# A change to a kernel

A Trainium2 kernel in raw Bass. Each change is traced through the code before it is run; then its result is given, and at the end why.

## The inputs

From the reference program:

~~~python
D_MODEL = 2048
BATCH = 1
SEQ = 512
DEPTH = 1
Q_BLOCK = 128
HEAD_WIDTH = 128
MLA_HEADS = (D_MODEL // 2) // HEAD_WIDTH
MLA_NOPE_DIM = 128
MLA_ROPE_DIM = 64
MLA_V_DIM = 128
MLA_QK_DIM = MLA_NOPE_DIM + MLA_ROPE_DIM
MLA_Q_RANK = 768
MLA_KV_RANK = 512
MLA_WIDTH = MLA_HEADS * MLA_V_DIM
FOX_HEADS = (D_MODEL // 2) // HEAD_WIDTH
FOX_HEAD_DIM = HEAD_WIDTH
FOX_WIDTH = FOX_HEADS * FOX_HEAD_DIM
D_MIX = MLA_WIDTH + FOX_WIDTH
ROPE_THETA = 10000.0
NORM_EPS = 1e-6
IN_SPLITS = (MLA_Q_RANK, MLA_KV_RANK, MLA_ROPE_DIM, MLA_WIDTH,
             FOX_WIDTH, FOX_WIDTH, FOX_WIDTH, FOX_HEADS, FOX_WIDTH)
D_IN = (MLA_Q_RANK + MLA_KV_RANK + MLA_ROPE_DIM + MLA_WIDTH
        + 4 * FOX_WIDTH + FOX_HEADS)
D_MIX_2 = D_MODEL
RMS_EPS = 1e-6
NEG_INF = -1e30
TINY = 1e-30
WIDTH_A = D_MIX_2 // 2
HEAD_DIM_A = 128
N_HEADS_A = WIDTH_A // HEAD_DIM_A
N_KV_A = 2
GROUP_A = N_HEADS_A // N_KV_A
KV_A = N_KV_A * HEAD_DIM_A
CMP_BLOCK = 32
CMP_STRIDE = 16
CMP_HIDDEN = 256
def setup_inputs(seed=0):
    out = dict(first_inputs(seed))
    for name, value in second_inputs(seed + 1).items():
        if name != "x":
            out[name + "_2"] = value
    return out
def setup_inputs(seed=0):
    import zlib
    import numpy as np
    out = dict(_drawn_inputs(seed))
    spreads = {}
    factors = {'g_q_latent': 8.0,
     'g_kv_latent': 7.053,
     'g_post': 4.019,
     'cmp_k_w1_2': 3.95,
     'cmp_k_w2_2': 3.97,
     'cmp_k_pos_2': 8.0,
     'cmp_v_pos_2': 6.965,
     'sinks_2': 27.795,
     'norm_g_2': 8.0,
     'final_g_2': 32.801}
    for name, (base, spread) in spreads.items():
        noise = np.random.default_rng([zlib.crc32(name.encode()), seed]).standard_normal(out[name].shape)
        drawn = base * np.exp(spread * noise) if base else spread * noise
        out[name] = __import__('jax').numpy.asarray(drawn.astype(out[name].dtype))
    for name, factor in factors.items():
        out[name] = (out[name] * factor).astype(out[name].dtype)
    return out
~~~

## The kernel

This version passes the check below. Parts that the changes do not touch are left out, as marked.

~~~python
import math
from contextlib import ExitStack
import concourse.bass as bass
from concourse import mybir
import numpy as np
F32 = mybir.dt.float32
F32R = mybir.dt.float32r
BF16 = mybir.dt.bfloat16
I32 = mybir.dt.int32
ALU = mybir.AluOpType
ACT = mybir.ActivationFunctionType
AX = mybir.AxisListType
S = 512
P = 128
# ... lines 15 to 23 left out
SLOTS = 4
# ... lines 25 to 32 left out
U_CMPIN = U_OUT1 + 32
U_KV = U_CMPIN + 8
U_GA = U_KV + 16
U_W1 = U_GA + 2
U_Q0 = U_W1 + 16
U_W2 = U_Q0 + 2
U_A = U_W2 + 3
U_KVB = U_A + 4 * (NHEAD - 1)
# ... lines 41 to 48 stand in the diff
N_MLA = N_G6 + 2
N_OUT1 = N_MLA + 28
N_CMPIN = N_OUT1 + 16
N_KV = N_CMPIN + 4
N_GA = N_KV + 8
N_A = N_GA + 1
N_KVB = N_A + 16
# ... lines 56 to 58 left out
ROW = [0, 128, 384, 768]
COL = [0, 512, 896, 1152]
CAUSAL = 1280
WROW = [0, 128, 384, 640]
WCOL = [0, 256, 512, 768]
BANDED = 896
# ... lines 65 to 71 left out
FIRST_BANK = {2: 0, 3: 1, 4: 2}
SC_FOX, SC_MLA, SC_A, SC_B = 128 ** -0.5, 192 ** -0.5, 128 ** -0.5, 64 ** -0.5
class At:
    def __init__(self, base, lap=0, per=0):
        self.base, self.lap, self.per = base, lap, per
    def __call__(self, more=0):
        return self.base + more + self.lap * self.per if self.per else self.base + more
    def on(self, more):
        return At(self.base + more, self.lap, self.per)
    def slot(self):
        assert self.per % SLOTS == 0
        return self.base % SLOTS
    def round(self):
        r = self.base // SLOTS
        return r + self.lap * (self.per // SLOTS) if self.per else r
# ... lines 87 to 90 left out
def _build(nc, d, ctx):
    base = -(-nc.sbuf_base // 32) * 32
    arena = nc.sbuf_usable_end - base
    at = {"next": base}
    def place(name, shape, dtype=F32, offset=None):
        size = int(np.prod(shape[1:])) * (2 if dtype == BF16 else 4)
        if offset is None:
            offset = at["next"]
            at["next"] = offset + -(-size // 32) * 32
        at[name] = offset
        assert offset + size <= base + arena, (name, offset + size - base - arena)
        return nc.alloc_sbuf_tensor_at(name, shape, dtype, offset=offset)
    raw = [place(f"raw{s}", [P, 1024]) for s in range(SLOTS)]
    wh = [place(f"wh{s}", [P, 1024], F32R) for s in range(SLOTS)]
    wl = [place(f"wl{s}", [P, 1024], F32R) for s in range(SLOTS)]
    xh = place("xh", [P, KT, S], F32R)
    xl = place("xl", [P, KT, S], F32R)
    o = place("o", [P, KT, S])
    rb = place("rb", [P, S])
    y = place("y", [P, S])
    yv = place("yv", [P, S])
    e_t = place("e_t", [P, S])
    gate = place("gate", [P, S])
# ... lines 114 to 128 left out
    stage = at["next"]
    acc = place("acc", [P, S], offset=at["prob"])
    sq = [place("sq0", [P, S], offset=at["prob"] + 2048), place("sq1", [P, S], offset=at["prob"] + 4096)]
    nrm = place("nrm", [P, S], offset=at["ptl"])
    nrt = place("nrt", [P, S], offset=at["ptl"] + 2048)
    def pair(name, shape, offset=None):
        size = 4 * int(np.prod(shape[1:]))
        if offset is None:
            offset = at["next"]
            at["next"] = offset + 2 * size
        return (place(name + "_h", shape, F32R, offset), place(name + "_l", shape, F32R, offset + size))
    cos_t = place("cos_t", [P, S])
# ... lines 141 to 146 stand in the diff
    selr = place("selr", [P, P], F32R)
    sel = place("sel", [P, NHEAD, P], offset=at["o"])
    trif = place("trif", [P, S], offset=at["o"] + 8192)
    tri = place("tri", [P, S], F32R, offset=at["o"] + 10240)
    cum = place("cum", [P, S], F32R, offset=at["o"] + 12288)
    lf = pair("lf", [P, NQ, P], offset=at["pth"])
    zf = place("zf", [P, 3, 32], offset=at["prob"])
    ang = [e_t, y, gate]
    posi = place("posi", [P, S], I32, offset=at["yv"])
    lat = place("lat", [P, QR_T + KV_T, S], offset=after_kr)
    at["next"] = after_kr
# ... lines 158 to 161 left out
    cosq, sinq = place("cosq", [P, S]), place("sinq", [P, S])
    rkv = place("rkv", [P, S], offset=at["prob"] + 5120)
    rq = place("rq", [P, S], offset=at["gate"])
    qb = pair("qb", [P, S], offset=at["xh"] + 12 * 2048)
    kb = pair("kb", [P, S], offset=at["xh"] + 14 * 2048)
    vb = (place("vb_h", [P, NQ, P], F32R, at["pth"] + 5120), place("vb_l", [P, NQ, P], F32R, at["ptl"] + 5120))
    xr1 = place("xr1", [P, 2, S], offset=at["y"])
    at["next"] = stage
# ... lines 170 to 174 left out
    kv0 = at["next"]
# ... lines 176 to 178 left out
    kvg = [group_kv(0, kv0), group_kv(1, at["o"] + 8 * 2048)]
    q2 = pair("q2", [P, S], offset=kv0 + 16384)
    pc = place("pc", [P, NQ, 32], offset=kv0 + 20480)
    pc3 = place("pc3", [P, NQ, 96], offset=kv0 + 20992)
    ptc = place("ptc", [96, S], F32R, at["yv"])
    cmp_in = [place("cmp_k", [P, 2, S], offset=at["gate"] + 12288), place("cmp_v", [P, 2, S], offset=at["gate"] + 8192)]
    blk = place("blk", [P, JB // 2, 64], offset=kv0 + 16384)
    blkp = [(place("blk_kh", [P, JB, 64], F32R, at["o"]), place("blk_kl", [P, JB, 64], F32R, at["gate"])),
            (place("blk_vh", [P, JB, 64], F32R, at["o"] + 8192), place("blk_vl", [P, JB, 64], F32R, at["gate"] + 12288))]
    hid = place("hid", [64, 2 * P], offset=at["o"])
    hide = place("hide", [64, 2 * P], offset=at["o"] + 1024)
    hidp = (place("hid_h", [P, 2, 2, 64], F32R, at["o"] + 2048),
            place("hid_l", [P, 2, 2, 64], F32R, at["o"] + 3072))
    vct = place("vct", [P, 2, 96], offset=kv0 + 20480)
    kbb = pair("kbb", [P, S], offset=kv0)
    vbz = (place("vbz_h", [P, 2, NQ, P], F32R, kv0 + 4096), place("vbz_l", [P, 2, NQ, P], F32R, kv0 + 8192))
    xr2 = [place("xr20", [P, S], offset=kv0), place("xr21", [P, S], offset=kv0 + 2048)]
# ... lines 196 to 205 left out
    sb = [bank(f"scores{i}") for i in range(4)]
    pj = [bank(f"strip{i}") for i in range(2)]
    po, px = bank("outputs"), bank("odds")
    def sem(name):
        return ctx.enter_context(nc.semaphore(name))
    raw_full = [sem(f"raw_full{s}") for s in range(SLOTS)]
    w_hi, w_lo, w_used = sem("w_hi"), sem("w_lo"), sem("w_used")
    cvec_in, consts_in, x_in = sem("cvec_in"), sem("consts_in"), [sem(f"x_in{i}") for i in range(9)]
    pos_in, tri_in, tab2_in = sem("pos_in"), sem("tri_in"), sem("tab2_in")
    x_hi, x_lo, sq_done, sq_used = sem("x_hi"), sem("x_lo"), sem("sq_done"), sem("sq_used")
    acc_ready, sum_done, ms_done, rs_done, rb_done = (sem("acc_ready"), sem("sum_done"), sem("ms_done"),
                                                      sem("rs_done"), sem("rb_done"))
    y_done, ev_act, r_done = sem("y_done"), sem("ev_act"), sem("r_done")
    vt_done = sem("vt_done")
    s_done, nm_done, p_exp, p_norm = sem("s_done"), sem("nm_done"), sem("p_exp"), sem("p_norm")
    pt_done, pt_hi, pt_lo, pv_done, o_done = (sem("pt_done"), sem("pt_hi"), sem("pt_lo"), sem("pv_done"),
                                              sem("o_done"))
    sc_done, pc_exp, pc_norm, ptc_done, ptc_hi, ptc_lo = (sem("sc_done"), sem("pc_exp"), sem("pc_norm"),
                                                          sem("ptc_done"), sem("ptc_hi"), sem("ptc_lo"))
    red, tab, lfs, lft, cumd, selc = sem("red"), sem("tab"), sem("lfs"), sem("lft"), sem("cumd"), sem("selc")
    krd, lat_act, cumh = sem("krd"), sem("lat_act"), sem("cumh")
    xn_in, xn_done, xn_out = sem("xn_in"), sem("xn_done"), sem("xn_out")
    xn_in2 = sem("xn_in2")
    xr1_in, x_added = sem("xr1_in"), [sem(f"x_added{i}") for i in range(4)]
# ... lines 230 to 235 stand in the diff
    block = ctx.enter_context(nc.Block())
    @block.sync
    def _(sp):
        sp.dma_start(cvec[:, :n], d["cvec"]).then_inc(cvec_in, 16)
        def x_part(i):
            tiles = slice(X_PARTS[i], X_PARTS[i + 1])
            sp.dma_start(o[:, tiles, :], d["xt"][:, tiles, :]).then_inc(x_in[i], 16)
# ... lines 243 to 280 left out
    def _(g):
        g.memset(nrt[:, :], 0.0).then_inc(warm, 1)
# ... lines 283 to 294 left out
        for j in range(2, KT):
# ... lines 296 to 298 left out
            g.dma_start(o[:, j, :], d["xt"][:, j, :], accum_op=ALU.add).then_inc(x_added[j % 4], 16)
# ... lines 300 to 306 left out
        g.wait_ge(r_done, N_KVB)
# ... lines 308 to 312 left out
        with g.Fori(0, KT // 2 - 1) as i:
            for j in range(2):
                g.wait_ge(y_done, N_OUT2 + 1 + j + i * 2)
# ... lines 316 to 319 left out
        for j in range(POOL_TILES):
            g.tensor_tensor(o[:, j, :], o[:, j, :], rb[:, :], ALU.mult).then_inc(fin_pool, 1)
    def three(pe, out, ah, al, bh, bl, first, last, shared=False):
        pe.matmul(out, ah, bh, start=first, stop=False, skip_group_check=shared)
        pe.matmul(out, ah, bl, start=False, stop=False, skip_group_check=shared)
        return pe.matmul(out, al, bh, start=False, stop=last, skip_group_check=shared)
    def unit(pe, u, tiles, out, first, last, operand=(xh, xl), ready=None, free=None):
        s = u.slot()
        pe.wait_ge(w_lo, u(1))
        if free is not None:
            pe.wait_ge(y_done, free)
        for i, (a, b) in enumerate(tiles):
            if ready is not None:
                pe.wait_ge(ready[0], ready[1] + b + 1)
            cols = slice(128 * a, 128 * a + 128)
            ins = three(pe, out, wh[s][:, cols], wl[s][:, cols], operand[0][:, b, :], operand[1][:, b, :],
                        first and i == 0, last and i == len(tiles) - 1)
        ins.then_inc(w_used, 1)
    def half(pe, u, n_at, h, free, ready=None, into=None):
        unit(pe, u, [(i, 8 * h + i) for i in range(8)], (into or pj[n_at % 2])[:, :], h == 0, h == 1,
             ready=ready, free=free if h == 0 else None)
    def scores(pe, a, terms, last_a=None):
        for t in range(NQ):
            keys = slice(0, P * (t + 1))
            mine = slice(P * t, P * t + P)
            out = sb[t][:, keys]
            for qq, kk in terms:
                three(pe, out, qq[0][:, mine], qq[1][:, mine], kk[0][:, keys], kk[1][:, keys], True, False)
            yield t, out, mine, keys
    def causal(pe, t, a):
        pe.matmul(sb[t][:, P * t:P * t + P], identb[:, :], maskd[:, :], start=False, stop=True).then_inc(s_done, 1)
    def pe_scores(pe, a, terms, forget=False, stacked=None, masks=NQ):
        for t, out, mine, keys in scores(pe, a, terms):
            if stacked is not None:
                pe.matmul(out, stacked[:, mine], kr[0][:, keys], start=False, stop=False)
                pe.matmul(out, stacked[:, mine], kr[1][:, keys], start=False, stop=False)
            if forget:
                pe.matmul(out, selr[:, :], cum[:, keys], start=False, stop=False)
            if t % masks == masks - 1:
                for done in range(t + 1 - masks, t + 1):
                    causal(pe, done, a)
    def pe_turn(pe, a):
        pe.wait_ge(p_norm, a + 1)
        for t in range(NQ):
            for w in range(t, NQ):
                ins = pe.transpose(sb[t][:, P * (w - t):P * (w - t) + P], prob[:, ROW[w] + P * t:ROW[w] + P * t + P],
                                   ident[:, :])
            ins.then_inc(pt_done, 1)
    def pe_out(pe, a, vv, first=True, last=True, outs_done=None):
        if first and outs_done is not None:
            pe.wait_ge(o_done, outs_done)
        for t in range(NQ):
            pe.wait_ge(pt_lo, 4 * a + t + 1)
            cols = slice(COL[t], COL[t] + S - P * t)
            ins = three(pe, po[:, P * t:S], vv[0][:, t, :], vv[1][:, t, :], pth[:, cols], ptl[:, cols],
                        first and t == 0, last and t == NQ - 1)
        if last:
            ins.then_inc(pv_done, 1)
    def pe_turn_v(pe, strip, into=px):
        pe.wait_ge(y_done, strip)
        pe.wait_ge(r_done, strip - 1)
        for t in range(NQ):
            ins = pe.transpose(into[:, P * t:P * t + P], yv[:, P * t:P * t + P], ident[:, :])
        ins.then_inc(vt_done, 1)
    def pe_together(pe, u, n_at, steps, count, order=NATURAL, strips=(0, 1)):
        for j in steps:
            pe.wait_ge(x_lo, count + j + 1)
            for s in strips:
# ... lines 388 to 390 left out
                if j == 0 and n_at + s >= 2:
                    pe.wait_ge(y_done, n_at + s - 1)
                cols = slice(P * (j % 8), P * (j % 8) + P)
                ins = three(pe, pj[(n_at + s) % 2][:, :], wh[at_.slot()][:, cols], wl[at_.slot()][:, cols],
                            xh[:, order[j], :], xl[:, order[j], :], j == 0, j == KT - 1)
                if j % 8 == 7:
                    ins.then_inc(w_used, 1)
    def pe_four(pe, u0, count, outs, summed, halved=False):
        for u in range(8):
# ... lines 400 to 404 left out
            for j, s in steps:
# ... lines 406 to 411 left out
                slot = (u0 + u) % SLOTS
                cols = slice(512 * (j % 2) + P * s, 512 * (j % 2) + P * s + P)
                ins = three(pe, outs[s][:, :], wh[slot][:, cols], wl[slot][:, cols], xh[:, j, :], xl[:, j, :],
                            j == 0, j == KT - 1)
                if j == KT - 1 and s < 3:
                    ins.then_inc(four_done, 1)
# ... lines 418 to 424 left out
    def pe_token_sums(pe, i, squared):
# ... lines 426 to 429 left out
        pe.wait_ge(ev_act, squared)
        for t in range(NQ):
            ins = pe.matmul(px[:, t:t + 1], e_t[:, P * t:P * t + P], ones[:, 0:1], start=False, stop=t == NQ - 1,
                            skip_group_check=True)
        ins.then_inc(sum_done, 1)
    def pe_spread(pe, k_, banks):
        for out in banks:
            pe.wait_ge(diag_done, NQ * (k_ + 1))
            pe.matmul(out[:, :], ones[:, :], gate[:, :], start=True, stop=True).then_inc(spread, 1)
    @block.tensor
    def _(pe):
        pe.wait_ge(warm, 1)
        for i in range(WARM_FIRST):
            pe.matmul(px[:, :], nrt[:, 0:P], nrt[:, :], start=True, stop=True)
        pe_four(pe, U_MISC, 0, sb, halved=True, summed=(0, 8))
        half(pe, At(U_FOX + 6), N_FOX + 3, 0, None)
        pe.wait_ge(lfs, 1)
        for t in range(NQ):
            ins = pe.transpose(px[:, P * t:P * t + P], yv[:, P * t:P * t + P], ident[:, :])
        ins.then_inc(lft, 1)
# ... lines 450 to 458 stand in the diff
                        ins = pe.matmul(px[:, P * t:S], lf[part][:, t, :], tri[:, 0:S - P * t],
# ... lines 460 to 466 stand in the diff
            for s in range(8):
                if s == 0:
                    pe.wait_ge(r_done, n_(-1))
                    pe.wait_ge(selc, h + 1)
                    pe_scores(pe, h, [(q, k)], forget=True)
                if s == 2:
                    pe_turn(pe, h)
# ... lines 474 to 478 left out
        with pe.Fori(0, NHEAD - 1) as h:
            fox(h, At(U_FOX + 8, h, 8), At(N_FOX + 4, h, 4), False)
# ... lines 481 to 490 left out
        half(pe, At(U_G6), N_G6, 0, N_G6 - 1)
        pe.wait_ge(ms_done, 2)
        pe_sum(pe, 2, sq[0])
        half(pe, At(U_G6 + 1), N_G6, 1, None)
        for s in range(2):
            half(pe, At(U_G6 + 2 + s), N_G6 + 1, s, None, into=po)
        def mla_unit(s, u, n_, first):
            which = [0, 1, 2, 3, 3, 4, 5, 6][s]
# ... lines 499 to 502 left out
                tiles = [(i, 3 * (s - 3) + i) for i in range(3)]
                f, l = s == 3, s == 4
            free = n_(which - 1) if which else n_(0)
            if first and which in FIRST_BANK:
                free = None
            if first and which == 0:
                free = n_(-2)
            if first and which == 5:
                free = n_(2)
            if first and which == 6:
                free = n_(1)
            into = sb[FIRST_BANK[which]] if first and which in FIRST_BANK else pj[which % 2]
            unit(pe, u.on(s), tiles, into[:, :], f, l, ready=(x_lo, KT) if first else None,
                 free=free if f else None)
        def pe_mla_scores(a, qq, kk, part):
            pe_scores(pe, a, [(qq, kk)], stacked=qr[part])
        def mla(p, u, n_, steps):
            a = A_MLA + 2 * p
            pe.wait_ge(r_done, n_(-3))
            pe_mla_scores(a, qa, ka, 0)
            if steps:
                mla_unit(0, u, n_, False)
# ... lines 525 to 538 left out
            pe.wait_ge(r_done, n_(-1))
# ... lines 540 to 551 left out
            else:
                pe_together(pe, U_OUT1, N_OUT1, range(11, 13), 2 * KT - 6, EARLY)
                pe.wait_ge(r_done, n_(0))
# ... lines 555 to 560 left out
        pe.wait_ge(y_done, n0(5))
# ... lines 562 to 571 left out
        for i in range(WARM_MID):
            pe.matmul(px[:, :], ones[:, :], gate[:, :], start=True, stop=True)
        pe_four(pe, U_CMPIN, 3 * KT - 6, sb, summed=(4, 7))
# ... lines 575 to 584 left out
        def turn_hidden(which):
            pe.wait_ge(gad, which + 1)
            for m in range(2):
                ins = pe.transpose(sb[2 + which][:, 64 * m:64 * m + 64], hid[:, P * m:P * m + P], ident[0:64, 0:64])
            ins.then_inc(hid_turned, 1)
        for which in range(2):
            pe.wait_ge(blk_lo, 2 * which + 2)
            for i in range(8):
                u = At(U_W1 + 8 * which + i)
                pe.wait_ge(w_lo, u(1))
                for a in range(4):
                    j = 4 * i + a
                    cols = slice(256 * a, 256 * a + 256)
                    ins = three(pe, sb[which][0:64, 0:256], blkp[which][0][:, j, :], blkp[which][1][:, j, :],
                                wh[u.slot()][:, cols], wl[u.slot()][:, cols], j == 0, j == JB - 1)
                ins.then_inc(w_used, 1)
                if which and i == 1:
# ... lines 602 to 608 left out
        pe.wait_ge(r_done, N_A)
        for which in range(2):
            for m in range(2):
                cols = slice(256 * which + 128 * m, 256 * which + 128 * m + 128)
                ins = three(pe, px[:, 64 * which:64 * which + 64], wh[u.slot()][:, cols], wl[u.slot()][:, cols],
                            hidp[0][:, which, m, :], hidp[1][:, which, m, :], m == 0, m == 1)
# ... lines 615 to 621 left out
        def a_head(h, g_, u, n_):
            kv = kvg[g_]
            a = A_A + 2 * h
            pe.wait_ge(r_done, n_(-1))
# ... lines 626 to 658 left out
        def b_scores(p):
            for t in range(NQ):
# ... lines 661 to 665 left out
                for i, (qi, ki) in enumerate(((0, 0), (0, 1), (1, 0))):
                    for hh in range(2):
                        r = slice(64 * hh, 64 * hh + 64)
                        pe.matmul(sb[2 * hh + t // 2][:, c0:c0 + w], q2[qi][r, mine], kbb[ki][r, keys],
                                  start=t % 2 == 0 and i == 0, stop=False, skip_group_check=True)
            for hh in range(2):
                for t in range(NQ):
                    c0 = WROW[t] - (384 if t >= 2 else 0)
                    out = sb[2 * hh + t // 2]
# ... lines 675 to 680 left out
        def b_pair(p, u, n_, steps):
            a = 2 * NHEAD + 16
            pe.wait_ge(r_done, n_(-1))
# ... lines 684 to 690 left out
            for hh in range(2):
                for t in range(NQ):
                    for w in range(t, min(t + 2, NQ)):
                        c0 = BANDED * hh + WROW[w] + (0 if w > t or t == 0 else P)
                        ins = pe.transpose(sb[2 * hh + t // 2][:, 256 * (t % 2) + P * (w - t):256 * (t % 2) + P * (w - t) + P],
# ... lines 696 to 705 left out
            for hh in range(2):
                for t in range(NQ):
                    w = P * (min(t + 2, NQ) - t)
                    cols = slice(BANDED * hh + WCOL[t], BANDED * hh + WCOL[t] + w)
                    ins = three(pe, po[:, P * t:P * t + w], vbz[0][:, hh, t, :], vbz[1][:, hh, t, :],
                                pth[:, cols], ptl[:, cols], hh == 0 and t == 0, hh == 1 and t == NQ - 1, True)
# ... lines 712 to 721 left out
        pe_spread(pe, 1, (po, sb[0]))
    def act_hi(a, u, cols=1024):
        s = u.slot()
        a.wait_ge(raw_full[s], (u.round() + 1) * 16)
        if u.per or u.base >= SLOTS:
            a.wait_ge(w_used, u(1 - SLOTS))
        a.activation(wh[s][:, :cols], raw[s][:, :cols], ACT.Copy).then_inc(w_hi, 1)
    def act_part(a, n_, dst, src):
        a.wait_ge(y_done, n_ + 1)
        a.activation(dst, src, ACT.Copy).then_inc(ev_act, 1)
    def act_part_v(a, turned, dst, src=px):
        a.wait_ge(vt_done, turned)
        a.activation(dst, src[:, :].rearrange("p (t d) -> p t d", t=NQ), ACT.Copy).then_inc(ev_act, 1)
    def act_gate(a, n_, src):
        a.wait_ge(y_done, n_ + 1)
        a.activation(e_t[:, :], src, ACT.Tanh, scale=0.5).then_inc(ev_act, 1)
    def act_exps(a, i, scale):
        a.wait_ge(nm_done, i + 1)
        for t in range(NQ):
            w = P * (t + 1)
            a.activation(prob[:, ROW[t]:ROW[t] + w], sb[t][:, 0:w], ACT.Exp, bias=nms[:, t:t + 1], scale=scale,
                         accum_out=lsum[:, t:t + 1]).then_inc(p_exp, 1)
    def act_turned(a, i):
        for t in range(NQ):
            a.wait_ge(pt_done, 4 * i + t + 1)
            w = S - P * t
            a.activation(pth[:, COL[t]:COL[t] + w], sb[t][:, 0:w], ACT.Copy).then_inc(pt_hi, 1)
    def act_rms(a, i):
        a.wait_ge(ms_done, i + 1)
        a.activation(nrt[:, :], nrm[:, :], ACT.Ln)
        a.drain()
        a.activation(nrt[:, :], nrt[:, :], ACT.Exp, scale=-0.5).then_inc(rs_done, 1)
# ... lines 754 to 757 left out
    def _(a):
        a.wait_ge(cvec_in, 16)
        a.activation(nms[:, 0:1], c("invf"), ACT.Copy)
        a.wait_ge(raw_first, 16)
        a.activation(wh[0][:, 0:512], raw[0][:, 0:512], ACT.Copy).then_inc(first_hi, 1)
        for j in range(KT):
            if j in X_PARTS:
                a.wait_ge(x_in[X_PARTS.index(j)], 16)
            a.activation(xh[:, j, :], o[:, j, :], ACT.Copy, scale=c("g_pre", j)).then_inc(x_hi, 1)
            if j == 0:
                a.wait_ge(raw_full[0], 16)
                a.activation(wh[0][:, 512:1024], raw[0][:, 512:1024], ACT.Copy).then_inc(w_hi, 1)
            if j >= 2:
                a.wait_ge(sq_used, j - 1)
            a.activation(sq[j % 2][:, :], o[:, j, :], ACT.Square).then_inc(sq_done, 1)
            if j % 2 and j < KT - 1:
                act_hi(a, At(j // 2 + 1))
        a.wait_ge(tab, 1)
# ... lines 776 to 783 stand in the diff
        a.wait_ge(lfs, 2)
        a.activation(zf[:, 1, :], zf[:, 1, :], ACT.Exp, scale=-1.0)
        a.drain()
        a.activation(zf[:, 1, :], zf[:, 1, :], ACT.Ln, bias=1.0).then_inc(lat_act, 1)
        act_hi(a, At(10))
        act_part_v(a, 1, v[0][:, :, :], po)
# ... lines 790 to 798 stand in the diff
                         else sel[:, reg, :], ACT.Copy).then_inc(selc, 1)
        act_sel(0, 0)
        act_hi(a, At(11))
        def fox(h, u, n_, last):
            for s in range(8):
                act_hi(a, u.on(s + LEAD))
                if s == 0:
# ... lines 806 to 827 left out
        with a.Fori(0, NHEAD - 1) as h:
            fox(h, At(U_FOX + 8, h, 8), At(N_FOX + 4, h, 4), False)
        fox(NHEAD - 1, At(U_GATE), At(N_GATE), True)
        def two_strips(u, evac):
            act_hi(a, u.on(2))
            act_hi(a, u.on(3))
            evac(0)
            act_hi(a, u.on(4))
# ... lines 836 to 841 stand in the diff
        def lat_hi(tiles):
            for j in tiles:
                g_ = c("g_q", j) if j < QR_T else c("g_kv", j - QR_T)
                a.activation(xh[:, j, :], lat[:, j, :], ACT.Copy, scale=g_).then_inc(x_hi, 1)
        with a.Fori(0, 4) as i:
            two_strips(At(U_LAT, i, 4), lambda j: lat_square(
                N_LAT + j + i * 2, lat[:, bass.ds(2 * i + j, 1), :].rearrange("p a n -> p (a n)")))
# ... lines 849 to 859 left out
        act_gate(a, N_G6, y[:, :])
# ... lines 861 to 866 left out
        act_gate(a, N_G6 + 1, y[:, :])
        def mla_evacs(n_, k_):
            if k_ in (2, 6):
                return
            if k_ == 3:
                a.wait_ge(y_done, n_(3) + 1)
                a.activation(qr[0][0:64, :], y[0:64, :], ACT.Copy)
                a.activation(qr[1][64:128, :], y[64:128, :], ACT.Copy).then_inc(ev_act, 1)
                return
            dst = {0: qa, 1: ka, 4: qb, 5: kb}[k_]
            act_part(a, n_(k_), dst[0][:, :], (yv if k_ == 4 else y)[:, :])
# ... lines 878 to 892 left out
        def out_hi(tiles):
            for j in tiles:
                a.activation(xh[:, j, :], o[:, j, :], ACT.Copy).then_inc(x_hi, 1)
# ... lines 896 to 944 left out
        def out_square(n_, src):
            a.wait_ge(y_done, n_ + 1)
            a.activation(e_t[:, :], src, ACT.Square).then_inc(ev_act, 1)
# ... lines 948 to 956 left out
        for j in range(KT):
# ... lines 958 to 961 left out
            a.activation(xh[:, j, :], o[:, j, :], ACT.Copy, scale=c("g_2", j)).then_inc(x_hi, 1)
# ... lines 963 to 980 left out
        def blocks_hi(i):
            a.wait_ge(blk_made, i + 1)
            a.activation(blkp[i // 2][0][:, 16 * (i % 2):16 * (i % 2) + 16, :], blk[:, :, :], ACT.Copy).then_inc(blk_hi, 1)
# ... lines 984 to 988 left out
        a.activation(gat[:, :, :], px[:, :].rearrange("p (t d) -> p t d", t=NQ)[:, :, 0:24], ACT.Tanh,
                     scale=0.5).then_inc(ev_act, 1)
        def hidden_hi(which):
            a.wait_ge(hid_turned, which + 1)
            a.activation(hidp[0][:, which, :, :], sb[2 + which][:, 0:P].rearrange("p (m c) -> p m c", m=2), ACT.Copy,
                         scale=0.5).then_inc(hact, 1)
        for which in range(2):
# ... lines 996 to 999 left out
            a.wait_ge(w_used, U_W1 + 8 * which + 8)
            a.activation(hide[:, :], sb[which][0:64, 0:256], ACT.Tanh, scale=0.5).then_inc(hact, 1)
# ... lines 1002 to 1006 left out
        a.activation(kcp[0][:, :], px[:, 0:64], ACT.Copy).then_inc(hact, 1)
        act_hi(a, At(U_W2 + 2))
        a.wait_ge(hpe, 1)
        a.activation(vcp[:, :, :], px[0:96, 0:256].rearrange("p (g d) -> p g d", g=2), ACT.Copy).then_inc(hact, 1)
        act_hi(a, At(U_A))
        act_hi(a, At(U_A + 1))
        def a_head(h, g_, u, n_, last):
# ... lines 1014 to 1025 left out
            a.activation(ptc[:, :], px[0:96, :], ACT.Copy).then_inc(ptc_hi, 1)
# ... lines 1027 to 1043 left out
        a.activation(vbz[0][:, 1, :, 64:128], pxv[:, :, 64:128], ACT.Copy).then_inc(ev_act, 1)
# ... lines 1045 to 1100 left out
        for j in range(POOL_TILES):
            a.activation(o[:, j, :], o[:, j, :], ACT.Copy, scale=c("g_fin", j)).then_inc(prescaled, 1)
# ... lines 1103 to 1109 left out
        a.activation(rb[:, :], sb[0][:, :], ACT.Copy).then_inc(rb_done, 1)
    def lo(v_, u, cols=1024):
        s = u.slot()
        v_.wait_ge(w_hi, u(1))
        v_.tensor_tensor(wl[s][:, :cols], raw[s][:, :cols], wh[s][:, :cols].bitcast(F32), ALU.subtract)\
          .then_inc(w_lo, 1)
    def take(v_, n_, bank_, used, times, dst, done=w_used):
        v_.drain()
        v_.wait_ge(done, used)
        src = pj[bank_] if isinstance(bank_, int) else bank_
        v_.tensor_tensor(dst, src[:, :], times[:, :], ALU.mult).then_inc(y_done, 1)
    def take_rope(v_, bank_, used, cos_, sin_, half_, dst, rows=P, done=w_used):
        v_.drain()
        v_.wait_ge(done, used)
        src = pj[bank_] if isinstance(bank_, int) else bank_
        for p0 in range(0, rows, 2 * half_):
            a_, b_ = slice(p0, p0 + half_), slice(p0 + half_, p0 + 2 * half_)
            v_.tensor_tensor(e_t[a_, :], src[b_, :], sin_[a_, :], ALU.mult)
            v_.tensor_tensor(e_t[b_, :], src[a_, :], sin_[b_, :], ALU.mult)
        v_.tensor_tensor(dst, src[0:rows, :], cos_[0:rows, :], ALU.mult)
        v_.drain()
        v_.tensor_tensor(dst, dst, e_t[0:rows, :], ALU.add).then_inc(y_done, 1)
    def rest(v_, n_, dst, src, hi):
        v_.drain()
        v_.wait_ge(ev_act, n_ + 1)
        v_.tensor_tensor(dst, src, hi.bitcast(F32), ALU.subtract).then_inc(r_done, 1)
    def rest_y(v_, n_, pr):
        rest(v_, n_, pr[1][:, :], y[:, :], pr[0][:, :])
    def rest_v(v_, n_, pr, src=px):
        rest(v_, n_, pr[1][:, :, :], src[:, :].rearrange("p (t d) -> p t d", t=NQ), pr[0][:, :, :])
    def silu(v_, n_, dst):
        v_.drain()
        v_.wait_ge(ev_act, n_ + 1)
        v_.scalar_tensor_tensor(dst, e_t[:, :], 1.0, y[:, :], ALU.add, ALU.mult).then_inc(r_done, 1)
# ... lines 1144 to 1150 left out
    def divide(v_, i, times=None):
# ... lines 1152 to 1158 left out
        for t in range(NQ):
            cols = slice(ROW[t], ROW[t] + P * (t + 1))
            ins = v_.tensor_scalar(prob[:, cols], prob[:, cols], rinv[:, t:t + 1], None, ALU.mult)
        ins.then_inc(p_norm, 1)
    def turned(v_, i):
        for t in range(NQ):
            v_.wait_ge(pt_hi, 4 * i + t + 1)
            w = S - P * t
            cols = slice(COL[t], COL[t] + w)
            v_.tensor_tensor(ptl[:, cols], sb[t][:, 0:w], pth[:, cols].bitcast(F32), ALU.subtract)\
# ... lines 1169 to 1177 left out
    def rms_ms(v_, i, width):
        v_.drain()
        v_.wait_ge(sum_done, i + 1)
        v_.tensor_scalar(nrm[:, :], px[:, :], 1.0 / width, EPS, ALU.mult, ALU.add).then_inc(ms_done, 1)
    def rms_rb(v_, i, dst):
        v_.drain()
        v_.wait_ge(rs_done, i + 1)
        v_.tensor_tensor(e_t[:, :], nrt[:, :], nrt[:, :], ALU.mult)
        v_.drain()
        v_.scalar_tensor_tensor(e_t[:, :], e_t[:, :], -0.5, nrm[:, :], ALU.mult, ALU.mult)
        v_.drain()
        v_.scalar_tensor_tensor(dst[:, :], e_t[:, :], 1.5, nrt[:, :], ALU.add, ALU.mult).then_inc(rb_done, 1)
        v_.drain()
    def token_rms(v_, i):
        v_.wait_ge(sum_done, i + 1)
        v_.tensor_scalar(nm[:, 0:4], px[:, 0:4], 1.0 / D, EPS, ALU.mult, ALU.add).then_inc(ms_done, 1)
# ... lines 1194 to 1200 left out
        v_.scalar_tensor_tensor(rinv[:, 4:8], rinv[:, 4:8], 1.5, rinv[:, 0:4], ALU.add, ALU.mult)
        v_.drain()
        for t in range(NQ):
            v_.tensor_scalar(gate[:, P * t:P * t + P], ident[:, :], rinv[:, 4 + t:5 + t], None, ALU.mult)\
              .then_inc(diag_done, 1)
    @block.vector
    def _(v_):
        v_.wait_ge(cvec_in, 16)
        def angles():
# ... lines 1210 to 1213 left out
            v_.tensor_scalar(ang[1][:, :], ang[0][:, :], 1.0 / (2 * math.pi), 12582912.0, ALU.mult, ALU.add)
            v_.drain()
            v_.tensor_scalar(ang[1][:, :], ang[1][:, :], -12582912.0, None, ALU.add)
        def reduce_angles():
# ... lines 1218 to 1220 left out
            for part in (c1, c2, c3):
                v_.drain()
                v_.scalar_tensor_tensor(ang[0][:, :], ang[1][:, :], -part, ang[0][:, :], ALU.mult, ALU.add)
        def both_angles():
            pi = 3.1415925
            v_.drain()
            v_.tensor_scalar(ang[2][:, :], ang[0][:, :], math.pi / 2, None, ALU.add)
# ... lines 1228 to 1231 left out
            v_.tensor_tensor(ang[2][:, :], ang[2][:, :], ang[1][:, :], ALU.add)
# ... lines 1233 to 1236 left out
        v_.tensor_tensor(wl[0][:, 0:512], raw[0][:, 0:512], wh[0][:, 0:512].bitcast(F32), ALU.subtract)\
          .then_inc(first_lo, 1)
        def x_rest(j, src, g_, count):
            v_.wait_ge(x_hi, count + j + 1)
            if g_ is None:
                v_.tensor_tensor(xl[:, j, :], src, xh[:, j, :].bitcast(F32), ALU.subtract).then_inc(x_lo, 1)
            else:
                v_.scalar_tensor_tensor(xl[:, j, :], src, g_, xh[:, j, :].bitcast(F32), ALU.mult, ALU.subtract)\
                  .then_inc(x_lo, 1)
        def square_in(j, count):
            v_.drain()
            v_.wait_ge(sq_done, count + j + 1)
            v_.tensor_tensor(acc[:, :], acc[:, :], sq[j % 2][:, :], ALU.add).then_inc(sq_used, 1)
        for j in range(KT):
# ... lines 1251 to 1253 left out
            if j == 0:
                v_.wait_ge(w_hi, 1)
                v_.tensor_tensor(wl[0][:, 512:1024], raw[0][:, 512:1024], wh[0][:, 512:1024].bitcast(F32), ALU.subtract)\
# ... lines 1257 to 1259 left out
            if j == 4:
                v_.wait_ge(pos_in, 16)
                angles()
            if j == 8:
                reduce_angles()
            if j == 12:
                both_angles()
# ... lines 1267 to 1283 stand in the diff
                         c("bf", 0, 32).rearrange("p (t h) -> p t h", t=NQ), ALU.add)
        v_.drain()
        v_.scalar_tensor_tensor(zf[:, 1, :], zf[:, 0, :], -1.0, zf[:, 0, :], ALU.mult, ALU.max).then_inc(lfs, 1)
        take(v_, 1, sb[3], U_FOX + 6, rb, yv[:, :])
        rest_y(v_, 0, q)
        lo(v_, At(10))
        v_.wait_ge(lat_act, 1)
        v_.scalar_tensor_tensor(zf[:, 2, :], zf[:, 0, :], 0.0, zf[:, 1, :], ALU.min, ALU.subtract)
        v_.drain()
        for col in (0, 32):
            v_.tensor_copy(lf[0][:, :, col:col + 8], z[2])
        v_.drain()
        for col in (0, 32):
            ins = v_.tensor_tensor(lf[1][:, :, col:col + 8], z[2], lf[0][:, :, col:col + 8].bitcast(F32), ALU.subtract)
        ins.then_inc(lfs, 1)
# ... lines 1299 to 1315 stand in the diff
            lo(v_, u.on(2))
            take(v_, None, 1 - b, u(0), rb, y[:, :])
            maxima(v_, h, SC_FOX)
            lo(v_, u.on(3))
            divide(v_, h)
            silu(v_, n_(-1), gate[:, :])
            for s in range(2, 8):
                lo(v_, u.on(s + LEAD))
                if s in (2, 4, 6):
                    j = s // 2 - 1
                    take(v_, None, (b + j) % 2, u(s), rb, yv[:, :] if j == 2 and not last else y[:, :])
# ... lines 1327 to 1332 left out
                if s == 4:
# ... lines 1334 to 1337 left out
                    head_out(v_, h, o_at(h + 8), gate[:, :])
                if s == 6 and last:
                    silu(v_, n_(2), o[:, 2, :])
                if s == 7:
                    if last:
                        take(v_, None, (b + 3) % 2, u(8), rb, y[:, :])
# ... lines 1344 to 1346 left out
        with v_.Fori(0, NHEAD - 1) as h:
            fox(h, At(U_FOX + 8, h, 8), At(N_FOX + 4, h, 4), False)
        fox(NHEAD - 1, At(U_GATE), At(N_GATE), True)
        def two_strips(u, evac):
            lo(v_, u.on(2))
            lo(v_, u.on(3))
            evac(0, u(2))
            lo(v_, u.on(4))
            lo(v_, u.on(5))
            evac(1, u(4))
        def gate_evac(j, used):
# ... lines 1358 to 1363 stand in the diff
            v_.drain()
            v_.wait_ge(ev_act, n_ + 1)
            v_.tensor_tensor(into[:, :], into[:, :], e_t[:, :], ALU.add).then_inc(r_done, 1)
        for first, laps, into in ((0, 3, acc), (3, 1, sq[0])):
            with v_.Fori(first, first + laps) as i:
                def evac(j, used):
                    take(v_, None, (N_LAT + j) % 2, used, rb,
                         lat[:, bass.ds(i * 2 + j, 1), :].rearrange("p a n -> p (a n)"))
                    lat_evac(N_LAT + j + i * 2, into)
# ... lines 1373 to 1381 left out
        take(v_, None, N_LAT % 2, u(2), rb, lat[:, 8, :])
# ... lines 1383 to 1386 left out
        take(v_, None, (N_LAT + 1) % 2, u(4), rb, lat[:, 9, :])
# ... lines 1388 to 1392 left out
        take(v_, None, N_G6 % 2, U_G6 + 2, rb, y[:, :])
        silu(v_, N_G6, o[:, 6, :])
        lo(v_, At(U_MLA))
        lo(v_, At(U_MLA + 1))
        lat_lo(range(QR_T + KV_T))
        take(v_, None, po, U_G6 + 4, rb, y[:, :])
        silu(v_, N_G6 + 1, o[:, 7, :])
        def mla_lo(u, s):
            m = (s + LEAD) % 8
            lo(v_, u.on(s + LEAD), 1024 if m < 2 else 128 * MLA_TILES[m])
        def mla_take(k_, used, first=False):
            from_ = sb[FIRST_BANK[k_]] if first and k_ in FIRST_BANK else k_ % 2
            if k_ == 3:
                take_rope(v_, from_, used, cosq, sinq, 32, y[:, :])
            else:
                take(v_, None, from_, used, rq if k_ in (0, 4) else rkv,
                     yv[:, :] if k_ in (2, 4, 6) else y[:, :])
        dst = {0: qa, 1: ka, 4: qb, 5: kb}
        def rest_of(n_, k_):
            if k_ == 3:
                v_.drain()
                v_.wait_ge(ev_act, n_(3) + 1)
                v_.tensor_tensor(qr[0][64:128, :], y[0:64, :], qr[0][0:64, :].bitcast(F32), ALU.subtract)
                v_.tensor_tensor(qr[1][0:64, :], y[64:128, :], qr[1][64:128, :].bitcast(F32), ALU.subtract)\
                  .then_inc(r_done, 1)
                return
            rest(v_, n_(k_), dst[k_][1][:, :], (yv if k_ == 4 else y)[:, :], dst[k_][0][:, :])
# ... lines 1420 to 1424 left out
        v_.tensor_tensor(cosq[:, :], cos_t[:, :], rq[:, :], ALU.mult)
        v_.tensor_tensor(sinq[:, :], sin_t[:, :], rq[:, :], ALU.mult)
# ... lines 1427 to 1436 left out
        def out_lo(steps_):
            for j in steps_:
                v_.wait_ge(x_hi, 2 * KT - 6 + j + 1)
                v_.tensor_tensor(xl[:, EARLY[j], :], o[:, EARLY[j], :], xh[:, EARLY[j], :].bitcast(F32), ALU.subtract)\
# ... lines 1441 to 1502 left out
        def add_square(n_):
            v_.drain()
            v_.wait_ge(ev_act, n_)
            v_.tensor_tensor(acc[:, :], acc[:, :], e_t[:, :], ALU.add).then_inc(r_done, 1)
        def out1(first, i, last=False):
            def evac(j, used):
                v_.drain()
                v_.wait_ge(w_used, used)
                v_.tensor_copy(o_at(first + j + i * 2), pj[(N_OUT1 + j) % 2][:, :]).then_inc(y_done, 1)
                if last and j == 1:
                    v_.drain().then_inc(r_done, 1)
# ... lines 1514 to 1532 left out
        def residual(j):
            v_.drain()
            v_.tensor_tensor(o[:, j, :], o[:, j, :], xr1[:, j, :], ALU.add).then_inc(xn_done, 1)
# ... lines 1536 to 1559 left out
        def take_cmp(j):
            b = sb[j]
            used, done = (j + 4, four_done) if j < 3 else (U_CMPIN + 8, w_used)
# ... lines 1563 to 1566 left out
            v_.drain().then_inc(r_done, 1)
# ... lines 1568 to 1581 left out
        def blocks_lo(i):
# ... lines 1583 to 1585 left out
            v_.tensor_tensor(blkp[i // 2][1][:, half_, :], blk[:, :, :], blkp[i // 2][0][:, half_, :].bitcast(F32),
                             ALU.subtract).then_inc(blk_lo, 1)
# ... lines 1588 to 1602 left out
        v_.wait_ge(ev_act, N_GA + 1 - 4)
        v_.tensor_scalar(gat[:, :, :], gat[:, :, :], 1.0, 0.5, ALU.add, ALU.mult).then_inc(r_done, 1)
        def hidden_lo(which):
            v_.drain()
            v_.wait_ge(hact, 2 * which + 2)
            v_.scalar_tensor_tensor(hidp[1][:, which, :, :], sb[2 + which][:, 0:P].rearrange("p (m c) -> p m c", m=2),
                                    0.5, hidp[0][:, which, :, :].bitcast(F32), ALU.mult, ALU.subtract).then_inc(hdve, 1)
        for which in range(2):
# ... lines 1611 to 1615 left out
            v_.wait_ge(hact, 2 * which + 1)
            v_.scalar_tensor_tensor(hid[:, :], hide[:, :], 1.0, sb[which][0:64, 0:256], ALU.add, ALU.mult).then_inc(gad, 1)
# ... lines 1618 to 1629 left out
        v_.tensor_tensor(vcp[32:64, :, :], px[32:64, 0:256].rearrange("p (g d) -> p g d", g=2),
                         vcp[32:64, :, :].bitcast(F32), ALU.subtract).then_inc(hdve, 1)
        lo(v_, At(U_A))
        lo(v_, At(U_A + 1))
        def a_head(h, g_, u, n_, last):
# ... lines 1635 to 1662 left out
            v_.tensor_tensor(ptc[64:96, :], px[64:96, :], ptc[64:96, :].bitcast(F32), ALU.subtract).then_inc(ptc_lo, 1)
# ... lines 1664 to 1686 left out
        v_.wait_ge(ev_act, N_KVB + 2 - 4)
        pxv = px[:, :].rearrange("p (t d) -> p t d", t=NQ)
        v_.tensor_tensor(vbz[1][:, 0, :, 0:64], pxv[:, :, 0:64], vbz[0][:, 0, :, 0:64].bitcast(F32), ALU.subtract)
        v_.tensor_tensor(vbz[1][:, 1, :, 64:128], pxv[:, :, 64:128], vbz[0][:, 1, :, 64:128].bitcast(F32),
                         ALU.subtract).then_inc(r_done, 1)
# ... lines 1692 to 1697 left out
        def b_pair(p, u, n_, steps):
# ... lines 1699 to 1727 left out
            for hh in range(2):
                for t in range(NQ):
                    w = P if t == 0 else 2 * P
                    cols = slice(BANDED * hh + WROW[t], BANDED * hh + WROW[t] + w)
# ... lines 1732 to 1767 left out
        def out2(first, i):
            def evac(j, used):
                v_.drain()
                v_.wait_ge(xn_in if j == 0 else xn_in2, 16 * (first // 2 + 1) + i * 16)
                v_.wait_ge(w_used, used)
                v_.tensor_tensor(o_at(first + j + i * 2), pj[(N_OUT2 + j) % 2][:, :], xr2[j][:, :], ALU.add)\
                  .then_inc(y_done, 1)
# ... lines 1775 to 1786 left out
        v_.tensor_tensor(o[:, 15, :], pj[(N_OUT2 + 1) % 2][:, :], xr2[1][:, :], ALU.add).then_inc(y_done, 1)
# ... lines 1788 to 1792 left out
def kernel(**inputs):
# ... lines 1794 to 1797 left out
    def cols(g):
# ... lines 1799 to 1861 left out
    both = [np.concatenate([64 * p + r(64), 64 * (p + 8) + r(64)]) for p in range(NPAIR)]
# ... lines 1863 to 1914 left out
~~~

## The check

Each version is built for the chip and then run in the instruction-level simulator with its race detector on. The run must end, and the outputs must be finite and agree with the reference within bounds. A version can fail by a data race, a semaphore race, a deadlock, NaN or inf, wrong values, a read of memory that it has not written, or a refusal by the build. The simulator fills memory that was never written with NaN and refuses most reads of bytes that still belong to an earlier tile. The race detector takes semaphore waits and drains, with what follows from them, as order. Queue order serves between TensorE's matmuls and transposes, except in the row-tile case below; on another engine it does not order a compute instruction's write after an earlier compute instruction's read, whatever the distance. It also counts as data races, when nothing orders them, two engines on one PSUM bank and 32-partition quadrant, reads included; two matmuls from different row tiles of one tiling mode into one bank and quadrant; and two Pool instructions in which different Q7 cores both read or both write the same 16 partitions, the cores being counted from each operand's start partition. A wait on an engine's compute instruction covers its earlier compute instructions. Most reads of SBUF or PSUM bytes last written under another tensor's name are refused, padding included.

## Change 1, to the kernel above

~~~diff
--- before.py
+++ after.py
@@ -41,8 +41,7 @@
 U_B = U_KVB + 4
 U_OUT2 = U_B + 4 * NPAIR
 U_END = U_OUT2 + 32
-N_MISC = 0
-N_FOX = 1
+N_FOX = 0
 N_GATE = N_FOX + 4 * NHEAD
 N_LAT = N_GATE + 6
 N_G6 = N_LAT + 10
@@ -141,6 +140,7 @@
     sin_t = place("sin_t", [P, S])
     kr = pair("kr", [P, S])
     after_kr = at["next"]
+    kraw = place("kraw", [P, S], offset=at["kr_h"])
     q = pair("q", [P, S])
     k = pair("k", [P, S])
     v = pair("v", [P, NQ, P])
@@ -230,6 +230,7 @@
     gad, hact, hdve, hpe, fin, stored = sem("gad"), sem("hact"), sem("hdve"), sem("hpe"), sem("fin"), sem("stored")
     blk_made, blk_hi, blk_lo, hid_turned = sem("blk_made"), sem("blk_hi"), sem("blk_lo"), sem("hid_turned")
     prescaled, fin_pool = sem("prescaled"), sem("fin_pool")
+    kraw_in, kr_roped, kr_hi = sem("kraw_in"), sem("kr_roped"), sem("kr_hi")
     scaled, warm = sem("scaled"), sem("warm")
     diag_done, spread = sem("diag_done"), sem("spread")
     four_done, raw_first, first_hi, first_lo = sem("four_done"), sem("raw_first"), sem("first_hi"), sem("first_lo")
@@ -450,9 +451,9 @@
         u = At(U_FOX + 7)
         pe.wait_ge(w_lo, u(1))
         for i in range(8):
-            if i == 2:
+            if i == 3:
                 pe_turn_v(pe, 2, into=po)
-            if i == 5:
+            if i == 7:
                 pe.wait_ge(lfs, 3)
                 for t in range(NQ):
                     for part in range(2):
@@ -460,7 +461,7 @@
                                         start=t == 0 and part == 0, stop=t == NQ - 1 and part == 1)
                 ins.then_inc(cumd, 1)
             cols = slice(P * i, P * i + P)
-            ins = three(pe, pj[0][:, :], wh[u.slot()][:, cols], wl[u.slot()][:, cols], xh[:, 8 + i, :], xl[:, 8 + i, :],
+            ins = three(pe, pj[(N_FOX + 3) % 2][:, :], wh[u.slot()][:, cols], wl[u.slot()][:, cols], xh[:, 8 + i, :], xl[:, 8 + i, :],
                         False, i == 7)
         ins.then_inc(w_used, 1)
         def fox(h, u, n_, last):
@@ -776,8 +777,10 @@
         a.activation(sin_t[:, :], ang[0][:, :], ACT.Sin)
         a.activation(cos_t[:, :], ang[2][:, :], ACT.Sin).then_inc(red, 1)
         act_hi(a, At(8))
+        act_hi(a, At(9))
+        a.wait_ge(four_done, 1)
+        a.activation(kraw[0:64, :], sb[0][0:64, :], ACT.Copy).then_inc(kraw_in, 1)
         act_rms(a, 0)
-        act_hi(a, At(9))
         a.wait_ge(tri_in, 32)
         a.activation(tri[:, :], trif[:, :], ACT.Copy)
         act_part(a, 0, q[0][:, :], y[:, :])
@@ -790,9 +793,6 @@
         act_part(a, 2, k[0][:, :], y[:, :])
         a.wait_ge(cumd, 1)
         a.activation(cum[0:64, :], px[0:64, :], ACT.Copy, scale=1.0 / SC_FOX).then_inc(cumh, 1)
-        a.wait_ge(y_done, 4)
-        a.activation(kr[0][0:64, :], y[0:64, :], ACT.Copy)
-        a.activation(kr[0][64:128, :], y[0:64, :], ACT.Copy).then_inc(ev_act, 1)
         a.wait_ge(krd, 1)
         def act_sel(i, reg):
             a.activation(selr[:, :], sel[:, reg, :].rearrange("p a n -> p (a n)") if not isinstance(reg, int)
@@ -836,6 +836,9 @@
             act_hi(a, u.on(5))
             evac(1)
         two_strips(At(U_GATE + 8), lambda j: act_gate(a, N_GATE + 4 + j, y[:, :]))
+        a.wait_ge(kr_roped, 1)
+        a.activation(kr[0][0:64, :], y[0:64, :], ACT.Copy)
+        a.activation(kr[0][64:128, :], y[0:64, :], ACT.Copy).then_inc(kr_hi, 1)
         def lat_square(n_, src):
             a.wait_ge(y_done, n_ + 1)
             a.activation(e_t[:, :], src, ACT.Square).then_inc(ev_act, 1)
@@ -1267,17 +1270,18 @@
         square_in(KT - 1, 0)
         v_.drain().then_inc(acc_ready, 1)
         lo(v_, At(8))
+        lo(v_, At(9))
         v_.memset(cum[64:128, :].bitcast(F32), 0.0)
         v_.wait_ge(red, 1)
         v_.tensor_scalar(sin_t[:, :], sin_t[:, :], c("sgn64"), None, ALU.mult)
         rms_ms(v_, 0, D)
         v_.memset(lf[0][:, :, :].bitcast(F32), 0.0)
         v_.memset(lf[1][:, :, :].bitcast(F32), 0.0)
-        lo(v_, At(9))
         rms_rb(v_, 0, rb)
         v_.wait_ge(four_done, 1)
+        v_.wait_ge(kraw_in, 1)
         v_.tensor_tensor(yv[:, :], sb[0][:, :], rb[:, :], ALU.mult).then_inc(lfs, 1)
-        take(v_, 0, sb[1], 2, rb, y[:, :], done=four_done)
+        take(v_, N_FOX, sb[1], 2, rb, y[:, :], done=four_done)
         z = [zf[:, i, :].rearrange("p (t h) -> p t h", t=NQ) for i in range(3)]
         v_.wait_ge(lft, 1)
         v_.tensor_tensor(z[0], px[:, :].rearrange("p (t d) -> p t d", t=NQ)[:, :, 64:72],
@@ -1299,17 +1303,9 @@
         take(v_, 2, sb[2], 3, rb, y[:, :], done=four_done)
         rest_v(v_, 1, v, po)
         rest_y(v_, 2, k)
-        v_.tensor_tensor(gate[:, :], cos_t[:, :], rb[:, :], ALU.mult)
-        v_.tensor_tensor(nrt[:, :], sin_t[:, :], rb[:, :], ALU.mult)
-        take_rope(v_, sb[0], 1, gate, nrt, 32, y[0:64, :], rows=64, done=four_done)
         v_.wait_ge(cumh, 1)
         v_.scalar_tensor_tensor(cum[32:64, :], px[32:64, :], 1.0 / SC_FOX, cum[32:64, :].bitcast(F32), ALU.mult,
                                 ALU.subtract).then_inc(krd, 1)
-        v_.drain()
-        v_.wait_ge(ev_act, 4)
-        v_.tensor_tensor(kr[1][0:64, :], y[0:64, :], kr[0][0:64, :].bitcast(F32), ALU.subtract)
-        v_.drain()
-        v_.tensor_copy(kr[1][64:128, :], kr[1][0:64, :].bitcast(F32)).then_inc(r_done, 1)
         lo(v_, At(11))
         def fox(h, u, n_, last):
             b = n_.base % 2
@@ -1358,6 +1354,18 @@
             take(v_, None, (N_GATE + j) % 2, used, rb, y[:, :])
             silu(v_, N_GATE + 4 + j, o[:, 4 + j, :])
         two_strips(At(U_GATE + 8), gate_evac)
+        v_.tensor_tensor(cosq[0:64, :], cos_t[0:64, :], rb[0:64, :], ALU.mult)
+        v_.tensor_tensor(sinq[0:64, :], sin_t[0:64, :], rb[0:64, :], ALU.mult)
+        v_.drain()
+        v_.tensor_tensor(e_t[0:32, :], kraw[32:64, :], sinq[0:32, :], ALU.mult)
+        v_.tensor_tensor(e_t[32:64, :], kraw[0:32, :], sinq[32:64, :], ALU.mult)
+        v_.tensor_tensor(y[0:64, :], kraw[0:64, :], cosq[0:64, :], ALU.mult)
+        v_.drain()
+        v_.tensor_tensor(y[0:64, :], y[0:64, :], e_t[0:64, :], ALU.add).then_inc(kr_roped, 1)
+        v_.wait_ge(kr_hi, 1)
+        v_.tensor_tensor(kr[1][0:64, :], y[0:64, :], kr[0][0:64, :].bitcast(F32), ALU.subtract)
+        v_.drain()
+        v_.tensor_copy(kr[1][64:128, :], kr[1][0:64, :].bitcast(F32))
         v_.memset(acc[:, :], 0.0)
         v_.memset(sq[0][:, :], 0.0)
         def lat_evac(n_, into):
~~~

### Trace

1. The diff, in order.
 - Constants: `N_MISC` goes and `N_FOX` becomes 0, so every later `N_*` falls by one and changes parity (`pj[n % 2]`).
 - SBUF: `kraw` [128, 512] F32 is laid over `kr_h`.
 - Semaphores: `kraw_in`, `kr_roped`, `kr_hi`.
 - PE: `pe_turn_v` moves to i = 3, the cumulative sum to i = 7; the second half of the gate strip goes to `pj[(N_FOX + 3) % 2]`.
 - ACT: `act_hi(At(9))` moves ahead of `act_rms`; `sb[0]` rows 0-63 are copied to `kraw`; the copies into `kr[0]` move after the gate strips.
 - DVE: `lo(At(9))` moves up; a wait on `kraw_in` is added; the early rope block goes, with its `y_done` and `r_done` increments; a rope from `kraw` with `cosq`/`sinq` is added after `two_strips`.

2. Counts at the start. Before, `y_done` ran q 1, v 2, k 3, rope 4, first gate 5, and laps began at index 5. Now it runs 1, 2, 3, gate 4, and laps begin at `N_FOX + 4` = 4. PE's `fox` waits `r_done` at n_(-1) = 3: q, v and k give exactly three. `silu(v_, n_(-1), ...)` waits `ev_act` >= 4: q, v, k, then the gate's Tanh. `pe_turn_v(pe, 2, ...)` still wants `y_done` 2 and `r_done` 1. The early counts close.

3. Bank of the first gate strip. `half(pe, At(U_FOX + 6), N_FOX + 3, 0, None)` now writes `pj[3 % 2]` = `pj[1]`, and the edited line continues there. DVE has b = 4 % 2 = 0 and takes from `1 - b` = 1. These agree.

4. Parity against MLA, whose banks are fixed by `pj[which % 2]`. Strip `N_G6` is now 48, in `pj[0]`. The first MLA unit writes `pj[0]` with `free = n_(-2)` = 48, which covers strip 47 only. Can it overwrite strip 48 before the take? `unit` first has `pe.wait_ge(w_lo, u(1))`, met by `lo(v_, At(U_MLA))`, which stands on DVE after `take(v_, None, N_G6 % 2, U_G6 + 2, ...)`. A wait on a DVE instruction covers its earlier ones, so this closes in spite of the short count.

5. Parity out of MLA. `N_OUT1` was 79 and is 78. The last pair's which 5 (index 76) is in `pj[1]`, and which 6 (index 77) in `pj[0]`. `pe_together` at s = 0 writes `pj[0]` after `y_done >= n_at + s - 1` = 77, while which 6's take makes it 78. Before, s = 0 went to `pj[1]` with 78, matching which 5. So this count is now one short for its bank. It also waits `x_lo`, and if DVE's which-6 take stands before the first `out_lo` step the order is there all the same. The lines placing those in the last MLA turn are left out, so this remains a possible data race, unsettled.

6. `kraw` as storage. `offset=at["kr_h"]` is recorded by `pair`, and the size of 2048 bytes matches. Rows 0-63 are written by ACT under the name `kraw`; DVE reads only those rows. ACT's later write of `kr[0]` follows `a.wait_ge(kr_roped, 1)`, which comes after every `kraw` read, and it rewrites all 128 rows under `kr_h`. No stale name is read.

7. Bank `sb[0]`. ACT reads it after `four_done` 1; DVE waits `kraw_in` before its own read. The two reads do not collide in the bank. The Fox scores come after `r_done` 3, later on DVE. This closes.

8. Deadlock from moving unit 9. `act_hi(At(9))` needs `w_used >= 6`; unit 5 was supplied by the earlier `act_hi`/`lo` pairs. `lo(At(9))` needs `w_hi` 10, and ACT gives it before `act_rms` waits `ms_done`, which DVE gives after that `lo`. ACT's `red` precedes `act_hi(At(8))`. No cycle shows. PE's wait on `lfs` 3 at i = 7 is the same wait, later. ACT waits `cumd` before `cum`, and DVE waits `cumh`; neither withholds anything the PE loop needs.

9. Order in the new rope. The `drain` after the `cosq`/`sinq` products orders them before use, and also orders `silu`'s reads of `e_t` and `y` before the new writes. The second `drain` precedes the sum. ACT's Tanh read of `y` finished before `silu` passed its `ev_act` wait. ACT's reads of `y` for `kr[0]` are followed by `kr_hi`, which DVE awaits. The final `tensor_copy` has no increment, but later `r_done` increments on DVE that the MLA scores wait for cover it. Where `cosq` and `sinq` lie is fixed by left-out lines; DVE has already waited for gate units that follow all Fox scores on PE.

10. Operand rules of the new rope. The old `take_rope` read its source from PSUM and its sine from SBUF, so each product had one SBUF tensor input. `kraw` is in SBUF, so both inputs now are:
 - `v_.tensor_tensor(e_t[0:32, :], kraw[32:64, :], sinq[0:32, :], ALU.mult)`: inputs start at partitions 32 and 0.
 - `v_.tensor_tensor(e_t[32:64, :], kraw[0:32, :], sinq[32:64, :], ALU.mult)`: inputs start at 0 and 32.

 Is this legal? The Trainium skill's VectorE page states that the compiler back end compares the start partitions of the SBUF inputs of `tensor_tensor`, among others, and refuses the instruction with NCC_IBIR297 when they differ. Neither instruction has a PSUM operand, and `place` allocates both tensors in SBUF. Does some other printed line do the same and pass? `rest_of` reads `y[0:64, :]` with `qr[0][0:64, :]`, and `y[64:128, :]` with `qr[1][64:128, :]`: equal input starts, with only the output elsewhere. `take_rope` for which 3 reads `pj` or `sb`, in PSUM. So the passing lines give no counterexample, and the rule is broken twice.

11. The remaining new instructions. `kraw[0:64]` with `cosq[0:64]`, `y` with `e_t`, and `y` with `kr[0]` all start at 0. The final copy has a single input. ACT's copies from `y[0:64]` have one tensor input, as before. Only the two half-rotation products break the rule.

12. Weighing. The counts, the alias and the semaphores hold where they are printed. The `pj[0]` wait at the start of OUT1 is a possible race that left-out lines may cover. The mismatched SBUF starts are certain, independent of schedule, and met at build time, before any run. The forecast is that the build for the chip refuses the first rotated product.

Verdict before the run: the build refuses it (chance of passing: 4 in 100).

### Result

The version failed with a data race.

~~~text
PsumBankConflict: PSUM bank conflict (core 0): DVE READ(strip0) and the earlier PE WRITE(strip0) both use PSUM bank 4, partitions 0-31, and nothing orders them: the earlier instruction is PE instruction #3578 and engine DVE is only synchronized with PE instructions through #3536.
Prior Instruction I-2176 :  PE Matmult out=[dt.float32@strip0_set:[[512, 128], [1, 512]]] in=[dt.float32r@xh_61_set+5632:[[8192, 128], [1, 512]], dt.float32r@wl2_59_set+128:[[1024, 128], [1, 128]]] start_tensor_calc=False stop_tensor_calc=False tile_size=(128, 128) tile_position=(0, 0) 
Current Instruction I-7282 : DVE TensorTensor wait:S[w_used]>=R[DVE_tmp_7230] out=[dt.float32@yv_66_set:[[512, 128], [1, 512]]] in=[dt.float32@strip0_set:[[512, 128], [1, 512]], dt.float32@rkv_120_set:[[512, 128], [1, 512]]] op=AluOpType.mult  update:S[y_done]++1
~~~

## Trying a fix

Step 5 found this. `yv` and `rkv` on strip0 mark an even MLA take, here `mla_take(6)`, strip 77. The matmul with `xh` offset 5632, tile 11, `wl2` offset 128 is likely step j = 1 of OUT1's strip 78. Its wait, 77, admits it; the repair needs 78 there, and likewise 49 for step 4's short count.

~~~diff
--- before.py
+++ after.py
@@ -391,5 +391,5 @@
                     pe.wait_ge(w_lo, at_(1))
                 if j == 0 and n_at + s >= 2:
-                    pe.wait_ge(y_done, n_at + s - 1)
+                    pe.wait_ge(y_done, n_at + s - (n_at + s != N_OUT1))
                 cols = slice(P * (j % 8), P * (j % 8) + P)
                 ins = three(pe, pj[(n_at + s) % 2][:, :], wh[at_.slot()][:, cols], wl[at_.slot()][:, cols],
@@ -508,5 +508,5 @@
                 free = None
             if first and which == 0:
-                free = n_(-2)
+                free = n_(-1)
             if first and which == 5:
                 free = n_(2)
~~~

PE's first OUT1 product now waits for `y_done` 78, which the take of strip 77 gives; `mla_unit(0, ...)` already waits for the same count, `n_(0)`, after the scores of other pairs, so a deadlock is unlikely. Count 49 for the first MLA strip is given before `lo(v_, At(U_MLA))`, which PE awaits anyway. The main risk is that the changed parity meets another fixed bank in left-out lines of the later attention parts. Chance of passing: 70 in 100.

The patched version passed the check.

The run confirms that PE and DVE are ordered on the bank and that no deadlock follows; the patched version was not run on a chip. It cures the fault and keeps the whole change, giving up only an overlap of OUT1's first product with the last take from its bank. The hunk for the first MLA strip makes that count exact where `w_lo` already gave the order; no run tested it alone. Which 2 also takes with `rkv` into `yv`, but in the last pair it is strip 73, which a wait for 77 already covers; that leaves `mla_take(6)` as the reader. The step j = 1 stays a guess: the matmul's weight columns fit j = 9 too, and `EARLY` and the unit slots are left out.

## Why change 1 failed

The deciding rule is the guard of two strips: a wait of n_at + s - 1 covers the strips up to the one two before, so it serves only while neighbours in one bank are at least two numbers apart. The odd `N_OUT1` kept that before the change. The bank rule is in the check and the Trainium skill's PSUM page. A chip could be harmed: `start=True` could overwrite a product not yet read, and that page says an overlap raises `PSUM_COLLISION`.

The trace in hindsight. Step 5 found the right wait, bank and shortfall, then left them as "possible" because `x_lo` might order them. The printed code argued against that. `xh` tiles from 12 on are overlaid by `qb` and `kb`, and `lat` fills 0 to 9, which leaves 10 and 11 free for early OUT1 steps; the Fox heads, `o` tiles 8 to 15 (`head_out(v_, h, o_at(h + 8), gate[:, :])`), are ready long before the last MLA take. `x_lo` for such a tile need not follow which 6. The lines that place the first `out_lo` steps are left out, so only the message settles that `x_lo` gave no order here and that the `y_done` wait had to.

Step 10 reads the operands and the page correctly, but the forecast that step 12 and the verdict drew from it was false. They took the VectorE page's NCC_IBIR297 as certain to stop this build, yet the patched version changes only two PE waits and keeps both `kraw` by `sinq` products. The check's build raised no such refusal; the passing run settles nothing about a chip.

Step 4 holds: `lo(v_, At(U_MLA))` follows the take of strip 48. Step 12 ranked the two faults wrongly.

To carry over. When a change shifts a running strip number whose parity picks a PSUM bank, check every neighbour that picks banks by its own fixed index, and recompute for each hand-over whether the `y_done` wait covers the last reader of that same bank.
